# A change to a kernel

A Trainium2 kernel in Tile for eight cores. Each change is traced through the code before it is run; then its result is given, and at the end why.

## The inputs

From the reference program:

~~~python
D_MODEL = 1024
BATCH = 1
SEQ = 512
DEPTH = 1
HEAD_DIM = 64
A_HEADS = 6
A_BRANCHES = ((128, 1), (512, 4), (2048, 16))
B_HEADS = 4
B_KEY_DIM = 32
B_VAL_DIM = 64
B_GATE_RANK = 16
B_GATE_TAU = 16.0
B_CHUNK = 16
C_HEADS = 6
C_BLOCK = 256
C_TOPK = 3
C_QCHUNK = 16
REL_BUCKETS = 32
REL_MAX_DIST = 2048
D_FF = 4 * D_MODEL
EPS = 1e-6
NEG_INF = -1e30
A_WIDTH = A_HEADS * HEAD_DIM
B_QK = B_HEADS * B_KEY_DIM
B_WIDTH = B_HEADS * B_VAL_DIM
C_WIDTH = C_HEADS * HEAD_DIM
MIX_WIDTH = A_WIDTH + B_WIDTH + C_WIDTH
IN_SIZES = (A_WIDTH, A_WIDTH, A_WIDTH, B_QK, B_QK, B_WIDTH, B_WIDTH, B_GATE_RANK, C_WIDTH, C_WIDTH, C_WIDTH)
IN_WIDTH = sum(IN_SIZES)
kernel_name = "hybrid_dilated_gla_moba_block"
_drawn_inputs = setup_float32
def setup_float32(seed: int = 0) -> dict:
    key = jax.random.key(0)
    ks = jax.random.split(key, 14)
    f32 = jnp.float32
    nrm = lambda k, shape, s: (jax.random.normal(k, shape, f32) * s)
    return {
        "x": nrm(ks[0], (BATCH, SEQ, D_MODEL), 1.0),
        "norm1_w": 1.0 + nrm(ks[1], (DEPTH, D_MODEL), 0.02),
        "w_in": nrm(ks[2], (DEPTH, D_MODEL, IN_WIDTH), D_MODEL ** -0.5),
        "gla_w_a2": nrm(ks[3], (DEPTH, B_GATE_RANK, B_QK), B_GATE_RANK ** -0.5),
        "gla_b_a": nrm(ks[4], (DEPTH, B_QK), 0.1),
        "gla_norm_w": 1.0 + nrm(ks[5], (DEPTH, B_WIDTH), 0.02),
        "w_out": nrm(ks[6], (DEPTH, MIX_WIDTH, D_MODEL), MIX_WIDTH ** -0.5),
        "norm2_w": 1.0 + nrm(ks[7], (DEPTH, D_MODEL), 0.02),
        "w_ff1": nrm(ks[8], (DEPTH, D_MODEL, D_FF), D_MODEL ** -0.5),
        "w_ff2": nrm(ks[9], (DEPTH, D_FF, D_MODEL), D_FF ** -0.5),
        "rel_bias": nrm(ks[10], (REL_BUCKETS, A_HEADS + C_HEADS), 0.2),
        "final_norm_w": 1.0 + nrm(ks[11], (D_MODEL,), 0.02),
    }
def setup_float32(seed=0):
    import zlib
    import numpy as np
    out = dict(_drawn_inputs(seed))
    spreads = {}
    factors = {'norm1_w': 3.58,
     'gla_b_a': 4.015,
     'gla_norm_w': 8.0,
     'norm2_w': 10.307,
     'final_norm_w': 8.026,
     'rel_bias': 3.944}
    for name, (base, spread) in spreads.items():
        noise = np.random.default_rng([zlib.crc32(name.encode()), seed]).standard_normal(out[name].shape)
        drawn = base * np.exp(spread * noise) if base else spread * noise
        out[name] = __import__('jax').numpy.asarray(drawn.astype(out[name].dtype))
    for name, factor in factors.items():
        out[name] = (out[name] * factor).astype(out[name].dtype)
    return out
def setup_inputs():
    return {k: jnp.asarray(v).astype(jnp.bfloat16) for k, v in setup_float32(0).items()}
~~~

## The kernel

This version passes the check below.

~~~python
import math
import ml_dtypes
import numpy as np
import concourse.bass as bass
from concourse import mybir
F32 = mybir.dt.float32
BF = mybir.dt.bfloat16
AF = mybir.ActivationFunctionType
ALU = mybir.AluOpType
AX = mybir.AxisListType
EPS = 1e-6
NEG = -1e30
NB = 768
T0 = 511
GROUPS = [list(range(8))]
def input_shard_spec():
    cores = ("core_a", "core_b", "hbm")
    return {
        "w_ff1": (None, None, cores),
        "w_ff2": (None, cores, None),
    }
def _bucket(d):
    n = np.maximum(d, 0)
    exact = 16
    logv = np.log(np.maximum(n, 1).astype(np.float32) / np.float32(exact)) / np.float32(math.log(2048 / exact))
    large = np.minimum(exact + (logv.astype(np.float32) * np.float32(exact)).astype(np.int32), 31)
    return np.where(n < exact, n, large)
def _line_table():
    d = T0 - np.arange(NB)
    b = _bucket(d)
    tab = np.zeros((36, NB), np.float32)
    ok = d >= 0
    for i in range(NB):
        if ok[i]:
            tab[b[i], i] = 1.0
    cnt = (d <= 128).astype(np.int32) + ((d % 4 == 0) & (d // 4 <= 128)) + ((d % 16 == 0) & (d // 16 <= 128))
    cnt = np.where(ok, cnt, 0)
    tab[32] = np.where(ok & (cnt == 0), NEG, 0.0)
    tab[33] = np.where(ok, 0.0, NEG)
    lnc = np.where(cnt > 0, np.log(np.maximum(cnt, 1)), 0.0).astype(np.float32)
    hi = lnc.astype(ml_dtypes.bfloat16).astype(np.float32)
    tab[34] = hi
    tab[35] = lnc - hi
    flags = np.zeros((4, 12), np.float32)
    flags[0, :6] = 1.0
    flags[1, :] = 1.0
    flags[2, :6] = 1.0
    flags[3, :6] = 1.0
    return tab, flags
def _decay_tables():
    s = np.arange(128)[:, None]
    t = np.arange(128)[None, :]
    W = np.zeros((128, 9, 128), np.float32)
    M = np.zeros((128, 8, 128), np.float32)
    for l in range(7):
        half = 1 << l
        right = (t // half) % 2 == 1
        ref = (t // half) * half
        W[:, l] = np.where(right, (s >= ref) & (s <= t), (s > t) & (s < ref + half))
        j, i = s, t
        M[:, l] = ((j // (2 * half)) == (i // (2 * half))) & ((j // half) % 2 == 0) & ((i // half) % 2 == 1)
    W[:, 7] = s > t
    W[:, 8] = s <= t
    M[:, 7] = s == t
    return W / 16.0, M
def kernel(tc, ins, outs):
    nc = tc.nc
    bf = lambda a: np.ascontiguousarray(a).astype(ml_dtypes.bfloat16)
    tab, flags = _line_table()
    W, M = _decay_tables()
    early = np.zeros((128, 256), np.float32)
    early[:, :128] = np.eye(128)
    early[:, 128:] = np.eye(128)[::-1]
    sel = np.zeros((128, 2, 32), np.float32)
    for i in range(2):
        for p in range(128):
            sel[p, i, 16 * i + p % 16] = 1.0
    hv = np.zeros((2, 128, 5), np.float32)
    for h in range(2):
        hv[h, :, 0] = (1 - h) / 16.0
        hv[h, :, 1] = h / 16.0
        hv[h, :, 2] = 1.0
        hv[h, 96:, 2] = h
        hv[h, :, 3] = h
    quad = np.zeros((128, 128), np.float32)
    for p in range(128):
        for c in range(4):
            quad[p, p % 32 + 32 * c] = 1.0 / 1024
    d_early = nc.inline_tensor(bf(early), name="c_early")
    d_tab = nc.inline_tensor(bf(tab), name="c_tab")
    d_flags = nc.inline_tensor(bf(flags), name="c_flags")
    d_w = nc.inline_tensor(bf(W.reshape(128, -1)), name="c_w")
    d_m = nc.inline_tensor(bf(M.reshape(128, -1)), name="c_m")
    d_sel = nc.inline_tensor(bf(sel.reshape(128, -1)), name="c_sel")
    d_hv = nc.inline_tensor(bf(hv), name="c_hv")
    d_quad = nc.inline_tensor(quad, name="c_quad")
    d_line = nc.dram_tensor("line_scratch", [12, NB], BF)
    from contextlib import ExitStack
    with ExitStack() as es:
        cst = es.enter_context(tc.sbuf_pool(name="cst", bufs=1))
        wk = es.enter_context(tc.sbuf_pool(name="wk", bufs=3))
        pp = es.enter_context(tc.psum_pool(name="pp", bufs=8))
        def bank(dt=F32, w=512):
            return pp.tile([128, w], dt, name="bank", tag="bank")
        def fl(ap):
            s = "abcdef"[: len(ap.shape) - 1]
            return ap.rearrange(f"p {' '.join(s)} -> p ({' '.join(s)})")
        V_, A_, G_, T_ = nc.vector, nc.scalar, nc.gpsimd, nc.tensor
        mm = T_.matmul
        win = ins["w_in"][0].rearrange("(k p) c -> p k c", p=128)
        xin = ins["x"][0].rearrange("(s p) c -> p s c", p=128)
        es.enter_context(tc.manual_schedule())
        A_.add_instruction(mybir.InstLoadActFuncSet(name=nc.get_next_instruction_name(), act_func_set_id=6, ins=[], outs=[]))
        q, a, g = nc.sync, nc.scalar, nc.gpsimd
        cE = cst.tile([128, 256], BF, name="cE")
        xs = cst.tile([128, 4, 1024], BF, name="xs")
        wr = cst.tile([16, 128], BF, name="wr")
        rel = cst.tile([36, 12], BF, name="rel")
        ctab = cst.tile([36, NB], BF, name="ctab")
        a.dma_start(out=wr[0:8, :], in_=ins["norm1_w"][0].rearrange("(k p) -> k p", p=128))
        q.dma_start(out=xs[:, 0, :], in_=xin[:, 0, :])
        a.dma_start(out=cE[:], in_=d_early[:])
        for s in range(1, 4):
            q.dma_start(out=xs[:, s, :], in_=xin[:, s, :])
        ident = cE[:, 0:128]
        flip = cE[:, 128:256]
        a.dma_start(out=wr[8:16, :], in_=ins["norm2_w"][0].rearrange("(k p) -> k p", p=128))
        a.dma_start(out=rel[0:32, :], in_=ins["rel_bias"][:])
        a.dma_start(out=rel[32:36, :], in_=d_flags[:])
        a.dma_start(out=ctab[:], in_=d_tab[:])
        pid = q.partition_id()
        m = q.snap(pid // 2)
        own = q.snap(pid * 64 + ((pid + 2) // 8) * 1552)
        wg = cst.tile([128, 8, 112], BF, name="wg")
        wh = cst.tile([128, 8, 96], BF, name="wh")
        wkk = cst.tile([128, 8, 128], BF, name="wkk")
        wv = cst.tile([128, 8, 256], BF, name="wv")
        q.dma_start(out=wg[:, :, 64:96], in_=win[:, :, bass.ds(1280 + m * 32, 32)])
        q.dma_start(out=wg[:, :, 96:112], in_=win[:, :, 1920:1936])
        q.dma_start(out=wg[:, :, 0:64], in_=win[:, :, bass.ds(own, 64)])
        q.dma_start(out=wh[:, :, 64:96], in_=win[:, :, bass.ds(1152 + m * 32, 32)])
        q.dma_start(out=wh[:, :, 0:64], in_=win[:, :, bass.ds(2064 + m * 64, 64)])
        q.dma_start(out=wkk[:, :, 0:64], in_=win[:, :, bass.ds(384 + own, 64)])
        q.dma_start(out=wkk[:, :, 64:128], in_=win[:, :, bass.ds(2448 + m * 64, 64)])
        cW = cst.tile([128, 9, 128], BF, name="cW")
        q.dma_start(out=fl(cW[:]), in_=d_w[:])
        q.dma_start(out=wv[:, :, 0:64], in_=win[:, :, bass.ds(768 + own, 64)])
        q.dma_start(out=wv[:, :, 64:128], in_=win[:, :, bass.ds(2832 + m * 64, 64)])
        q.dma_start(out=wv[:, :, 128:192], in_=win[:, :, bass.ds(1408 + m * 64, 64)])
        q.dma_start(out=wv[:, :, 192:256], in_=win[:, :, bass.ds(1664 + m * 64, 64)])
        warm = cst.tile([128, 512], BF, name="warm")
        V_.memset(warm[:], 0.0)
        epsc = cst.tile([128, 1], F32, name="epsc")
        V_.memset(epsc[:], EPS)
        Qx = cst.tile([128, 4, 128], BF, name="Qx")
        V_.memset(Qx[:], 0.0)
        gpid = g.partition_id()
        gm = g.snap(gpid // 2)
        gpar = g.snap(gpid % 2)
        tpar = T_.snap(T_.partition_id() % 2)
        vpid = V_.partition_id()
        vh = V_.snap(vpid % 2)
        vo_ = V_.snap(1 - vpid % 2)
        apid = A_.partition_id()
        ah = A_.snap(apid % 2)
        ao_ = A_.snap(1 - apid % 2)
        wa2 = cst.tile([16, 32], BF, name="wa2")
        g.dma_start(out=wa2[:], in_=ins["gla_w_a2"][0][:, bass.ds(gm * 32, 32)])
        bA = cst.tile([128, 32], BF, name="bA")
        bv = ins["gla_b_a"][:, bass.ds(gm * 32, 32)]
        g.dma_start(out=bA[:], in_=bass.AP(bv.tensor, bv.offset, [[0, 128], [1, 32]]))
        chv = cst.tile([128, 5], BF, name="chv")
        g.dma_start(out=chv[:], in_=d_hv[bass.ds(gpar, 1)].rearrange("o p c -> (o p) c"))
        nw = cst.tile([128, 64], BF, name="nw")
        nv = ins["gla_norm_w"][:, bass.ds(gm * 64, 64)]
        g.dma_start(out=nw[:], in_=bass.AP(nv.tensor, nv.offset, [[0, 128], [1, 64]]))
        def heat(n):
            if n:
                b = bank()
                for _ in range(n):
                    mm(b[:], warm[:, 0:128], warm[:], start=True, stop=True)
        heat(6)
        xT = cst.tile([128, 8, 4, 128], BF, name="xT")
        ssq = cst.tile([128, 4], F32, name="ssq")
        w12 = cst.tile([128, 16], F32, name="w12")
        wps = bank()
        mm(wps[:, 0:8], wr[0:8, :], ident[0:8, 0:8], start=True, stop=True)
        V_.tensor_copy(w12[:, 0:8], wps[:, 0:8])
        w1b = w12[:, 0:6].unsqueeze(2)
        def square(s):
            junk = wk.tile([128, 1024], BF, name="junk")
            A_.activation(junk[:], xs[:, s, :], AF.Square, scale=1.0 / 32, accum_out=ssq[:, s : s + 1])
        square(0)
        for s in range(4):
            b = bank(BF, 1024)
            for k in range(8):
                T_.transpose(b[:, 128 * k : 128 * k + 128], xs[:, s, 128 * k : 128 * k + 128], ident)
            V_.tensor_tensor(
                xT[:, 0:6, s, :], b[:, 0:768].rearrange("p (k t) -> p k t", k=6), w1b.to_broadcast([128, 6, 128]), op=ALU.mult
            )
            for k in (6, 7):
                A_.activation(xT[:, k, s, :], b[:, 128 * k : 128 * k + 128], AF.Copy, scale=w12[:, k : k + 1])
            if s < 2:
                square(s + 1)
        square(3)
        lsb = cst.tile([12, NB], BF, name="lsb")
        for c0, c1 in ((0, 512), (512, NB)):
            b = bank()
            mm(b[0:12, 0 : c1 - c0], rel[:], ctab[:, c0:c1], start=True, stop=True)
            V_.tensor_copy(lsb[:, c0:c1], b[0:12, 0 : c1 - c0])
        q.dma_start(out=d_line[:], in_=lsb[:])
        biasO = cst.tile([128, 512], BF, name="biasO")
        biasS = cst.tile([128, 512], BF, name="biasS")
        cM = cst.tile([128, 8, 128], BF, name="cM")
        q.dma_start(out=fl(cM[:]), in_=d_m[:])
        q.dma_start(out=biasS[:], in_=bass.AP(d_line, (8 + m) * NB + 128 - (pid % 2) * 128, [[1, 128], [1, 512]]))
        q.dma_start(out=biasO[:], in_=bass.AP(d_line, pid * NB, [[1, 128], [1, 512]]))
        wo = cst.tile([128, 8, 1024], BF, name="wo")
        wout = ins["w_out"][0]
        q.dma_start(out=wo[64:128, 0:4, :], in_=wout[768:1024].rearrange("(k p) c -> p k c", p=64))
        q.dma_start(out=wo[0:64, 0:6, :], in_=wout[0:384].rearrange("(k p) c -> p k c", p=64))
        q.dma_start(out=wo[0:64, 6:8, :], in_=wout[640:768].rearrange("(k p) c -> p k c", p=64))
        q.dma_start(out=wo[64:128, 4:8, :], in_=wout[384:640].rearrange("(k p) c -> p k c", p=64))
        xr = cst.tile([64, 1024], BF, name="xr")
        xb = ins["x"][0].rearrange("(b g q t) c -> b g q t c", b=2, g=2, q=4, t=32)
        sb = q.snap(pid // 4)
        sq = q.snap(pid % 4)
        for gg in range(2):
            q.dma_start(
                out=xr[32 * gg : 32 * gg + 32, :],
                in_=xb[bass.ds(sb, 1), gg, bass.ds(sq, 1)].rearrange("b q t c -> (b q t) c"),
            )
        wf1 = cst.tile([128, 8, 512], BF, name="wf1")
        f1 = ins["w_ff1"][0].rearrange("(k p) c -> p k c", p=128)
        for c in range(2):
            q.dma_start(out=wf1[:, 4 * c : 4 * c + 4, :], in_=f1[:, 4 * c : 4 * c + 4, :])
        wf2 = cst.tile([128, 4, 1024], BF, name="wf2")
        f2 = ins["w_ff2"][0].rearrange("(k p) c -> p k c", p=128)
        for c in range(2):
            q.dma_start(out=wf2[:, 2 * c : 2 * c + 2, :], in_=f2[:, 2 * c : 2 * c + 2, :])
        cS = cst.tile([128, 2, 32], BF, name="cS")
        q.dma_start(out=fl(cS[:]), in_=d_sel[:])
        cP = cst.tile([128, 128], F32, name="cP")
        q.dma_start(out=cP[:], in_=d_quad[:])
        fw = cst.tile([128, 256], BF, name="fw")
        fwd = ins["final_norm_w"]
        for c in range(4):
            q.dma_start(out=fw[32 * c : 32 * c + 32, :], in_=bass.AP(fwd, 256 * c, [[0, 32], [1, 256]]))
        rstd = cst.tile([128, 4], F32, name="rstd")
        A_.activation(rstd[:], ssq[:], AF.Ln, bias=epsc[:])
        A_.activation(rstd[:], rstd[:], AF.Exp, scale=-0.5)
        rhl = cst.tile([128, 2, 4], BF, name="rhl")
        V_.tensor_copy(rhl[:, 0, :], rstd[:])
        V_.tensor_tensor(rhl[:, 1, :], rstd[:], rhl[:, 0, :], op=ALU.subtract)
        gps = bank()
        for k in range(8):
            mm(gps[0:112, :], wg[:, k, :], fl(xT[:, k]), start=k == 0, stop=k == 7)
        baT = cst.tile([16, 512], BF, name="baT")
        A_.copy(baT[:], gps[96:112, :])
        hps = bank()
        xTh = xT[:].rearrange("p k (j h) t -> p k j h t", j=2)
        for k in range(8):
            mm(hps[0:96, 0:256], wh[:, k, :], xTh[:, k, :, bass.ds(tpar, 1), :].rearrange("p j o t -> p (j o) t"), start=k == 0, stop=k == 7)
        rb = bank()
        for s in range(4):
            for c in range(2):
                mm(
                    rb[:, 128 * s : 128 * s + 128], rhl[:, c, s : s + 1].to_broadcast([128, 128]), ident, start=c == 0, stop=c == 1
                )
        zps = bank()
        for s in range(4):
            mm(zps[:, 32 * s : 32 * s + 32], baT[:, 128 * s : 128 * s + 128], wa2[:], start=True, stop=True)
        rsb = cst.tile([128, 4, 128], F32, name="rsb")
        rsbf = fl(rsb[:])
        A_.copy(rsbf[:, 0:256], rb[:, 0:256])
        V_.tensor_copy(rsbf[:, 256:512], rb[:, 256:512])
        kps = bank()
        for k in range(8):
            mm(kps[:], wkk[:, k, :], fl(xT[:, k]), start=k == 0, stop=k == 7)
        def half(ap, hreg):
            return ap.rearrange("p (j h t) -> p j h t", j=2, h=2)[:, :, bass.ds(hreg, 1), :].rearrange("p j o t -> p (j o) t")
        def tile_of(ap, j, hreg):
            return ap.rearrange("p (j h t) -> p j h t", j=2, h=2)[:, j, bass.ds(hreg, 1), :].rearrange("p o t -> p (o t)")
        zr = cst.tile([128, 4, 32], F32, name="zr")
        for s in range(4):
            V_.scalar_tensor_tensor(zr[:, s, :], zps[:, 32 * s : 32 * s + 32], rstd[:, s : s + 1], bA[:], op0=ALU.mult, op1=ALU.add)
        lz = cst.tile([128, 128], F32, name="lz")
        A_.activation(lz[:], fl(zr[:]), AF.Abs)
        A_.activation(lz[:], lz[:], AF.Exp, scale=-1.0)
        A_.activation(lz[:], lz[:], AF.Ln, bias=1.0)
        BkP = cst.tile([128, 128], BF, name="BkP")
        BqP = cst.tile([64, 128], BF, name="BqP")
        QT = cst.tile([128, 4, 128], BF, name="QT")
        KT = cst.tile([128, 512], BF, name="KT")
        la = cst.tile([128, 128], BF, name="la")
        for gq in range(4):
            hr = vh if gq < 2 else vo_
            V_.tensor_tensor(
                BkP[32 * gq : 32 * gq + 32, :], tile_of(gps[64:96, :], gq % 2, hr), tile_of(rsbf[64:96, :], gq % 2, hr), op=ALU.mult
            )
        for o, hr in ((0, vh), (1, vo_)):
            V_.scalar_tensor_tensor(
                la[:, 64 * o : 64 * o + 64].rearrange("p (j c) -> p j c", j=2),
                half(fl(zr[:]), hr), 0.0, half(lz[:], hr), op0=ALU.min, op1=ALU.subtract,
            )
        V_.scalar_tensor_tensor(
            QT[64:128, 0:2, ::-1], hps[0:64, 0:256].rearrange("p (j t) -> p j t", j=2), 0.125, half(rsbf[0:64, :], vh),
            op0=ALU.mult, op1=ALU.mult,
        )
        V_.tensor_tensor(KT[:], kps[:], rsbf, op=ALU.mult)
        V_.scalar_tensor_tensor(
            QT[0:64, :, ::-1], gps[0:64, :].rearrange("p (s t) -> p s t", s=4), 0.125, rsb[0:64], op0=ALU.mult, op1=ALU.mult
        )
        for j in range(2):
            V_.scalar_tensor_tensor(
                BqP[32 * j : 32 * j + 32, :], hps[64:96, 128 * j : 128 * j + 128], 32.0**-0.5, tile_of(rsbf[64:96, :], j, vh),
                op0=ALU.mult, op1=ALU.mult,
            )
        cWf = fl(cW[:])
        d0, d1, d2 = bank(), bank(), bank()
        mm(d0[0:64, :], la[:, 0:64], cWf[:, 0:512], start=True, stop=True)
        mm(d1[0:64, 0:384], la[:, 0:64], cWf[:, 512:896], start=True, stop=True)
        mm(d2[:, 0:256], la[:], cWf[:, 896:1152], start=True, stop=True)
        pairs = {0: ((2, 0), (3, 1)), 1: ((0, 4),), 2: ((0, 1), (3, 1)), 3: ((0, 4),)}
        for gq in range(4):
            rows = slice(32 * gq, 32 * gq + 32)
            for n, (src, col) in enumerate(pairs[gq]):
                mm(
                    d2[rows, 256:257], la[:, 32 * src : 32 * src + 32], chv[:, col : col + 1],
                    start=n == 0, stop=n == len(pairs[gq]) - 1, tile_position=(0, 32 * gq),
                )
        G = cst.tile([64, 7, 128], BF, name="G")
        Gc = cst.tile([128, 2, 128], BF, name="Gc")
        Fe = cst.tile([128, 1], F32, name="Fe")
        A_.activation(fl(G[:, 0:4]), d0[0:64, :], AF.Exp)
        A_.activation(fl(G[:, 4:7]), d1[0:64, 0:384], AF.Exp)
        A_.activation(fl(Gc[:]), d2[:, 0:256], AF.Exp)
        A_.activation(Fe[:], d2[:, 256:257], AF.Exp)
        V = cst.tile([128, 4, 128], BF, name="V")
        VB = cst.tile([128, 4, 64], BF, name="VB")
        Ost = cst.tile([128, 6, 64], BF, name="Ost")
        den = cst.tile([128, 6], F32, name="den")
        rden = cst.tile([128, 6], F32, name="rden")
        nmx = cst.tile([128, 6], F32, name="nmx")
        units = [("s", 1, 512), ("o", 3, 512), ("s", 0, 256), ("o", 2, 384), ("o", 1, 256), ("o", 0, 128)]
        sbank = {}
        ss = {}
        Lt, Pt, PTt = {}, {}, {}
        opb = []
        def uS(u):
            kind, t, n = units[u]
            if u < 5:
                sbank[u] = bank()
            bk, c0 = (sbank[u], 0) if u < 5 else (sbank[3], 384)
            r0 = 64 if kind == "s" else 0
            ss[u] = bk[:, c0 : c0 + n]
            mm(ss[u], QT[r0 : r0 + 64, t, :], KT[r0 : r0 + 64, 0:n], start=True, stop=True)
        def uX(u):
            kind, t, n = units[u]
            bt = (biasS if kind == "s" else biasO)[:, 512 - n : 512]
            Lt[u] = wk.tile([128, 512], F32, name="L")
            V_.tensor_tensor_reduce(
                out=Lt[u][:, 0:n], in0=ss[u], in1=bt, scale=-1.0, scalar=3.0e38, op0=ALU.add, op1=ALU.min, accum_out=nmx[:, u : u + 1]
            )
            Pt[u] = wk.tile([128, 512], BF, name="P")
            A_.activation(Pt[u][:, 0:n], Lt[u][:, 0:n], AF.Exp, scale=-1.0, bias=nmx[:, u : u + 1], accum_out=den[:, u : u + 1])
        def uT(u, eng=None):
            kind, t, n = units[u]
            b = bank(BF, 1024)
            for kb in range(n // 128):
                T_.transpose(b[:, 128 * kb : 128 * kb + 128], Pt[u][:, 128 * kb : 128 * kb + 128], ident)
            PTt[u] = wk.tile([128, 512], BF, name="PT")
            if eng is A_:
                A_.copy(PTt[u][:, 0:n], b[:, 0:n])
            else:
                V_.tensor_copy(PTt[u][:, 0:n], b[:, 0:n])
        def uO(u):
            kind, t, n = units[u]
            if not opb:
                opb.append(bank())
            o = opb[0][:, 64 * u : 64 * u + 64]
            v0 = 64 if kind == "s" else 0
            nb = n // 128
            for kb in range(nb):
                mm(o, PTt[u][:, 128 * kb : 128 * kb + 128], V[:, kb, v0 : v0 + 64], start=kb == 0, stop=kb == nb - 1)
            V_.reciprocal(rden[:, u : u + 1], den[:, u : u + 1])
            A_.activation(Ost[:, u, :], o, AF.Copy, scale=rden[:, u : u + 1])
        Kd = cst.tile([64, 7, 128], BF, name="Kd")
        Qd = cst.tile([64, 7, 128], BF, name="Qd")
        Fv = cst.tile([128, 2], F32, name="Fv")
        Kt = cst.tile([128, 128], BF, name="Kt")
        K1 = cst.tile([128, 128], BF, name="K1")
        K0 = cst.tile([128, 128], BF, name="K0")
        Am = cst.tile([128, 2, 8, 128], BF, name="Am")
        Ax = cst.tile([128, 4, 128], BF, name="Ax")
        def values():
            vps = bank()
            for s in range(4):
                for k in range(8):
                    mm(vps[:, 128 * s : 128 * s + 128], xT[:, k, s, :], wv[:, k, 0:128], start=k == 0, stop=k == 7)
            for s in range(4):
                A_.activation(V[:, s, :], vps[:, 128 * s : 128 * s + 128], AF.Copy, scale=rstd[:, s : s + 1])
        rr = cst.tile([128, 2, 64], BF, name="rr")
        def values_b():
            bps = bank()
            for s in range(4):
                for k in range(8):
                    mm(bps[:, 64 * s : 64 * s + 64], xT[:, k, s, :], wv[:, k, 128:192], start=k == 0, stop=k == 7)
            for j in range(2):
                for k in range(8):
                    lt = xTh[:, k, j, bass.ds(tpar, 1), :].rearrange("p o t -> p (o t)")
                    mm(bps[:, 256 + 64 * j : 320 + 64 * j], lt, wv[:, k, 192:256], start=k == 0, stop=k == 7)
            for s in range(4):
                hs = ah if s % 2 == 0 else ao_
                A_.activation(
                    VB[:].rearrange("p (o j) c -> p o j c", o=2)[:, bass.ds(hs, 1), s // 2, :].rearrange("p o c -> p (o c)"),
                    bps[:, 64 * s : 64 * s + 64], AF.Copy, scale=rstd[:, s : s + 1],
                )
            V_.tensor_tensor(
                rr[:], bps[:, 256:384].rearrange("p (j c) -> p j c", j=2),
                rstd[:].rearrange("p (j h) -> p j h", j=2)[:, :, bass.ds(vh, 1)].to_broadcast([128, 2, 64]), op=ALU.mult,
            )
        def levels(j):
            r = slice(32 * j, 32 * j + 32)
            for lg in range(2):
                b = bank()
                for l2 in range(4):
                    l = 4 * lg + l2
                    kk = Kd[r, l, :] if l < 7 else BkP[r, :]
                    qq = Qd[r, l, :] if l < 7 else BqP[r, :]
                    mm(b[:, 128 * l2 : 128 * l2 + 128], kk, qq, start=True, stop=True)
                V_.tensor_tensor(
                    Am[:, j, 4 * lg : 4 * lg + 4], b[:].rearrange("p (a b) -> p a b", a=4), cM[:, 4 * lg : 4 * lg + 4], op=ALU.mult
                )
        def cross():
            b = bank()
            mm(b[:, 0:384], K1[:], fl(Qx[:, 0:3]), start=True, stop=True)
            mm(b[:, 384:512], K0[:], Qx[:, 3], start=True, stop=True)
            A_.copy(fl(Ax[:]), b[:])
        uS(0)
        uS(1)
        uX(0)
        values()
        V_.tensor_tensor(Kd[:], G[:], BkP[0:64].unsqueeze(1).to_broadcast([64, 7, 128]), op=ALU.mult)
        V_.tensor_tensor(Qd[:], G[:], BqP[:].unsqueeze(1).to_broadcast([64, 7, 128]), op=ALU.mult)
        G_.tensor_tensor(Fv[:, 0:1], Fe[:], chv[:, 2:3], op=ALU.mult)
        G_.tensor_copy(Fv[:, 1:2], chv[:, 3:4])
        for o0, blk, j in ((0, 0, 1), (64, 1, 1), (96, 2, 1), (64, 3, 0)):
            G_.tensor_tensor(Qx[o0 : o0 + 32, blk, :], BqP[32 * j : 32 * j + 32, :], Gc[32 * j : 32 * j + 32, 1, :], op=ALU.mult)
        uX(1)
        uS(2)
        values_b()
        levels(0)
        uT(0)
        uX(2)
        levels(1)
        V_.tensor_tensor(Kt[:], BkP[:], Gc[:, 0, :], op=ALU.mult)
        V_.tensor_scalar(K1[:], Kt[:], Fv[:, 0:1], None, op0=ALU.mult)
        V_.tensor_scalar(K0[:], Kt[:], Fv[:, 1:2], None, op0=ALU.mult)
        uO(0)
        uT(1)
        uS(3)
        uS(5)
        uX(3)
        cross()
        er = cst.tile([128, 2, 64], F32, name="er")
        V_.tensor_scalar(er[:], rr[:], -1.0, 80.0, op0=ALU.mult, op1=ALU.min)
        A_.activation(er[:], er[:], AF.Exp)
        A_.activation(er[:], er[:], AF.Ln, bias=1.0)
        A_.activation(er[:], er[:], AF.Exp, scale=-1.0)
        sg = cst.tile([128, 2, 64], F32, name="sg")
        V_.tensor_tensor(sg[:], rr[:], nw[:].unsqueeze(1).to_broadcast([128, 2, 64]), op=ALU.mult)
        V_.tensor_tensor(sg[:], sg[:], er[:], op=ALU.mult)
        uO(1)
        uT(2)
        uS(4)
        uX(4)
        ob = bank()
        for j in range(2):
            terms = [(Am[:, j, l, :], j) for l in range(8)]
            terms += [(Ax[:, 0, :], 0), (Ax[:, 1, :], 2), (Ax[:, 2, :], 3)] if j == 1 else [(Ax[:, 3, :], 2)]
            for n, (lt, s) in enumerate(terms):
                mm(ob[:, 64 * j : 64 * j + 64], lt, VB[:, s, :], start=n == 0, stop=n == len(terms) - 1)
        bss = cst.tile([128, 2], F32, name="bss")
        for j in range(2):
            junk = wk.tile([128, 64], BF, name="junk2")
            A_.activation(junk[:], ob[:, 64 * j : 64 * j + 64], AF.Square, scale=0.125, accum_out=bss[:, j : j + 1])
        uO(2)
        OT0 = cst.tile([64, 2, 256], BF, name="OT0")
        OT2 = cst.tile([128, 2, 256], BF, name="OT2")
        uT(3)
        ts = bank()
        for j in range(2):
            mm(ts[0:64, 128 * j : 128 * j + 128], Ost[:, 2 - 2 * j, :], flip, start=True, stop=True)
        A_.copy(OT2[64:128, 0, :], ts[0:64, 0:256])
        uX(5)
        brs = cst.tile([128, 2], F32, name="brs")
        A_.activation(brs[:], bss[:], AF.Ln, bias=epsc[:])
        A_.activation(brs[:], brs[:], AF.Exp, scale=-0.5)
        uT(4)
        uO(3)
        yB = cst.tile([128, 2, 64], BF, name="yB")
        for j in range(2):
            V_.scalar_tensor_tensor(
                yB[:, j, :], ob[:, 64 * j : 64 * j + 64], brs[:, j : j + 1], sg[:, j, :], op0=ALU.mult, op1=ALU.mult
            )
        uT(5)
        uO(4)
        tb = bank()
        for j in range(2):
            mm(tb[0:64, 128 * j : 128 * j + 128], yB[:, j, :], ident, start=True, stop=True)
        A_.copy(OT2[64:128, 1, :], tb[0:64, 0:256])
        uO(5)
        to = bank()
        for t, u in ((3, 1), (2, 3), (1, 4), (0, 5)):
            mm(to[0:64, 128 * t : 128 * t + 128], Ost[:, u, :], flip, start=True, stop=True)
        wps = bank()
        mm(wps[:, 0:16], wr[:], ident[0:16, 0:16], start=True, stop=True)
        ov = OT0[:].rearrange("p g (j t) -> p j g t", j=2)
        tv = to[0:64, :].rearrange("p (j g t) -> p j g t", j=2, g=2)
        A_.copy(ov[:, 1], tv[:, 1])
        V_.tensor_copy(ov[:, 0], tv[:, 0])
        V_.tensor_copy(w12[:, 8:16], wps[:, 8:16])
        mixT = cst.tile([128, 512], BF, name="mixT")
        U = [cst.tile([128, 8, 2, 64], BF, name=f"U{c}") for c in range(4)]
        rec = [cst.tile([128, 1024], BF, name=f"rec{i}") for i in range(4)]
        gath = [cst.tile([32, 8, 1024], BF, name=f"gath{i}") for i in range(2)]
        with tc.collective(
            replica_groups=GROUPS,
            shared_outs=[mixT[:], *(u[:] for u in U), *(r[:] for r in rec), *(r[:] for r in gath)],
            sems=13,
        ) as cc:
            sm = cc.sems
            ex = cc.remote_dma_broadcast_einops
            ex(mixT[64:128, 0:256].rearrange("p (R t) -> p R t", R=8), OT2[64:128, 0, :], remote_sem=sm[1], rearrange="R p (S t) -> S p R t")
            ex(mixT[0:64, :].rearrange("p (R g t) -> p R g t", R=8, g=2), OT0[:], remote_sem=sm[2], rearrange="R p g (S t) -> S p R g t")
            ex(mixT[64:128, 256:512].rearrange("p (R t) -> p R t", R=8), OT2[64:128, 1, :], remote_sem=sm[0], rearrange="R p (S t) -> S p R t")
            cc.wait_inc(sm[1], 16, acquire=[mixT[64:128, 0:256]])
            cc.wait_inc(sm[2], 16, acquire=[mixT[0:64, :]])
            cc.wait_inc(sm[0], 16, acquire=[mixT[64:128, 256:512]])
            x2b = cst.tile([128, 8, 64], BF, name="x2b")
            uTl = [cst.tile([128, 2, 64], BF, name=f"uT{c}") for c in range(4)]
            for c in range(4):
                x2 = bank()
                for c2 in range(2):
                    ct = 2 * c + c2
                    o = x2[:, 64 * c2 : 64 * c2 + 64]
                    cols = slice(128 * ct, 128 * ct + 128)
                    mm(o, xr[:, cols], ident[0:64, 0:64], start=True, stop=False)
                    for k in range(8):
                        mm(o, wo[:, k, cols], mixT[:, 64 * k : 64 * k + 64], start=False, stop=k == 7)
                xv = x2[:, 0:128].rearrange("p (a b) -> p a b", a=2)
                V_.tensor_tensor(
                    uTl[c][:], xv, w12[:, 8 + 2 * c : 10 + 2 * c].unsqueeze(2).to_broadcast([128, 2, 64]), op=ALU.mult
                )
                A_.copy(x2b[:, 2 * c : 2 * c + 2, :], xv)
                ex(U[c][:], uTl[c][:], remote_sem=sm[3 + c], repeat="R p c t -> S p R c t")
            for c in range(4):
                cc.wait_inc(sm[3 + c], 16, acquire=[U[c][:]])
            xt = bank()
            for ct in range(8):
                c4 = ct // 2
                for gg in range(2):
                    o0 = 256 * gg + 128 * (ct % 2)
                    mm(
                        xt[32 * c4 : 32 * c4 + 32, o0 : o0 + 128], x2b[:, ct, 32 * gg : 32 * gg + 32], ident,
                        start=True, stop=True, tile_position=(0, 32 * c4),
                    )
            x2t = cst.tile([128, 2, 256], F32, name="x2t")
            V_.tensor_copy(fl(x2t[:]), xt[:])
            s2 = cst.tile([128, 2], F32, name="s2")
            for gg in range(2):
                jk = wk.tile([128, 256], BF, name="jk")
                A_.activation(jk[:], x2t[:, gg, :], AF.Square, accum_out=s2[:, gg : gg + 1])
            RT = cst.tile([128, 4, 512], BF, name="RT")
            zs = [bank() for _ in range(4)]
            for c in range(4):
                for ft in range(4):
                    for k2 in range(2):
                        k = 2 * c + k2
                        mm(zs[ft][:], wf1[:, k, 128 * ft : 128 * ft + 128], U[c][:, :, k2, :], start=k == 0, stop=k == 7)
            for ft in range(4):
                rl = wk.tile([128, 512], BF, name="rl")
                A_.activation(
                    rl[:].rearrange("p (i r a) -> p r i a", i=4, r=8), zs[ft][:].rearrange("p (r i a) -> p r i a", r=8, i=4), AF.Relu
                )
                V_.tensor_tensor(RT[:, ft, :], rl[:], rl[:], op=ALU.mult)
            sp2 = bank()
            mm(sp2[:, 0:2], cP[:], s2[:], start=True, stop=True)
            rs2 = cst.tile([128, 2], F32, name="rs2")
            V_.tensor_scalar(rs2[:], sp2[:, 0:2], EPS, None, op0=ALU.add)
            V_.reciprocal(rs2[:], rs2[:])
            od = outs[0][0].rearrange("(b g q t) c -> g b t q c", b=2, g=2, q=4, t=32)
            yps = {}
            def ff2(i):
                st = wk.tile([128, 1024], BF, name="st")
                for c in range(2):
                    b = bank()
                    for ft in range(4):
                        mm(b[:], RT[:, ft, 128 * i : 128 * i + 128], wf2[:, ft, 512 * c : 512 * c + 512], start=ft == 0, stop=ft == 3)
                    if c == 0:
                        V_.tensor_copy(st[:, 0:512], b[:])
                    else:
                        A_.copy(st[:, 512:1024], b[:])
                ex(rec[i][:], st[:], remote_sem=sm[7 + i], rearrange="R (S a) f -> S (R a) f")
                cc.wait_inc(sm[7 + i], 16, acquire=[rec[i][:]])
            def reduce(gg):
                yp = yps[gg] = bank()
                for ii in range(2):
                    for c4 in range(4):
                        mm(
                            yp[32 * c4 : 32 * c4 + 32, 0:256], cS[:, ii, :], rec[2 * gg + ii][:, 256 * c4 : 256 * c4 + 256],
                            start=ii == 0, stop=ii == 1, tile_position=(0, 32 * c4),
                        )
            def final(gg):
                yp = yps[gg]
                vo = cst.tile([128, 256], F32, name=f"vo{gg}")
                V_.scalar_tensor_tensor(vo[:], yp[:, 0:256], rs2[:, gg : gg + 1], x2t[:, gg, :], op0=ALU.mult, op1=ALU.add)
                s3 = cst.tile([128, 1], F32, name=f"s3{gg}")
                jk = wk.tile([128, 256], BF, name="jk")
                A_.activation(jk[:], vo[:], AF.Square, accum_out=s3[:])
                vf = cst.tile([128, 256], F32, name=f"vf{gg}")
                V_.tensor_tensor(vf[:], vo[:], fw[:], op=ALU.mult)
                mm(yp[:, 256:257], cP[:], s3[:], start=True, stop=True)
                r3 = cst.tile([128, 1], F32, name=f"r3{gg}")
                A_.activation(r3[:], yp[:, 256:257], AF.Ln, bias=epsc[:])
                A_.activation(r3[:], r3[:], AF.Exp, scale=-0.5)
                fo = cst.tile([32, 1024], BF, name=f"fo{gg}")
                for c4 in range(4):
                    rows = slice(32 * c4, 32 * c4 + 32)
                    d = fo[:, 256 * c4 : 256 * c4 + 256]
                    if c4 % 2 == 0:
                        V_.tensor_scalar(d, vf[rows, :], r3[rows, :], None, op0=ALU.mult)
                    else:
                        A_.activation(d, vf[rows, :], AF.Copy, scale=r3[rows, :])
                ex(gath[gg][:], fo[:], remote_sem=sm[11 + gg], repeat="R p f -> S p R f")
                cc.wait_inc(sm[11 + gg], 16, acquire=[gath[gg][:]])
                for b2 in range(2):
                    eng = q if b2 == 0 else a
                    eng.dma_start(out=od[gg, b2], in_=gath[gg][:, 4 * b2 : 4 * b2 + 4, :])
            ff2(0)
            ff2(1)
            ff2(2)
            ff2(3)
            reduce(0)
            final(0)
            reduce(1)
            final(1)
~~~

## The check

Each version is built for the chip and then run in the instruction-level simulator with its race detector on. The run must end, and the outputs must be finite and agree with the reference within bounds. A version can fail by a data race, a semaphore race, a deadlock, NaN or inf, wrong values, a read of memory that it has not written, or a refusal by the build. The simulator fills memory that was never written with NaN and refuses most reads of bytes that still belong to an earlier tile. Tile gives a tile its slot at its first write; tiles of one tag take their slots in the order in which the code first writes them, while other ready work may be reordered; a deadlock over slots is found when the kernel is built.

## Change 1, to the kernel above

~~~diff
--- before.py
+++ after.py
@@ -68,9 +68,10 @@
     bf = lambda a: np.ascontiguousarray(a).astype(ml_dtypes.bfloat16)
     tab, flags = _line_table()
     W, M = _decay_tables()
-    early = np.zeros((128, 256), np.float32)
+    early = np.zeros((128, 268), np.float32)
     early[:, :128] = np.eye(128)
-    early[:, 128:] = np.eye(128)[::-1]
+    early[:, 128:256] = np.eye(128)[::-1]
+    early[32:36, 256:268] = flags
     sel = np.zeros((128, 2, 32), np.float32)
     for i in range(2):
         for p in range(128):
@@ -88,7 +89,6 @@
             quad[p, p % 32 + 32 * c] = 1.0 / 1024
     d_early = nc.inline_tensor(bf(early), name="c_early")
     d_tab = nc.inline_tensor(bf(tab), name="c_tab")
-    d_flags = nc.inline_tensor(bf(flags), name="c_flags")
     d_w = nc.inline_tensor(bf(W.reshape(128, -1)), name="c_w")
     d_m = nc.inline_tensor(bf(M.reshape(128, -1)), name="c_m")
     d_sel = nc.inline_tensor(bf(sel.reshape(128, -1)), name="c_sel")
@@ -112,10 +112,10 @@
         es.enter_context(tc.manual_schedule())
         A_.add_instruction(mybir.InstLoadActFuncSet(name=nc.get_next_instruction_name(), act_func_set_id=6, ins=[], outs=[]))
         q, a, g = nc.sync, nc.scalar, nc.gpsimd
-        cE = cst.tile([128, 256], BF, name="cE")
+        cE = cst.tile([128, 268], BF, name="cE")
         xs = cst.tile([128, 4, 1024], BF, name="xs")
         wr = cst.tile([16, 128], BF, name="wr")
-        rel = cst.tile([36, 12], BF, name="rel")
+        rel = cst.tile([32, 12], BF, name="rel")
         ctab = cst.tile([36, NB], BF, name="ctab")
         a.dma_start(out=wr[0:8, :], in_=ins["norm1_w"][0].rearrange("(k p) -> k p", p=128))
         q.dma_start(out=xs[:, 0, :], in_=xin[:, 0, :])
@@ -124,10 +124,9 @@
             q.dma_start(out=xs[:, s, :], in_=xin[:, s, :])
         ident = cE[:, 0:128]
         flip = cE[:, 128:256]
-        a.dma_start(out=wr[8:16, :], in_=ins["norm2_w"][0].rearrange("(k p) -> k p", p=128))
-        a.dma_start(out=rel[0:32, :], in_=ins["rel_bias"][:])
-        a.dma_start(out=rel[32:36, :], in_=d_flags[:])
-        a.dma_start(out=ctab[:], in_=d_tab[:])
+        a.dma_start(out=rel[:], in_=ins["rel_bias"][:])
+        g.dma_start(out=ctab[:], in_=d_tab[:])
+        g.dma_start(out=wr[8:16, :], in_=ins["norm2_w"][0].rearrange("(k p) -> k p", p=128))
         pid = q.partition_id()
         m = q.snap(pid // 2)
         own = q.snap(pid * 64 + ((pid + 2) // 8) * 1552)
@@ -157,7 +156,6 @@
         gpid = g.partition_id()
         gm = g.snap(gpid // 2)
         gpar = g.snap(gpid % 2)
-        tpar = T_.snap(T_.partition_id() % 2)
         vpid = V_.partition_id()
         vh = V_.snap(vpid % 2)
         vo_ = V_.snap(1 - vpid % 2)
@@ -180,12 +178,10 @@
                 for _ in range(n):
                     mm(b[:], warm[:, 0:128], warm[:], start=True, stop=True)
         heat(6)
+        tpar = T_.snap(T_.partition_id() % 2)
         xT = cst.tile([128, 8, 4, 128], BF, name="xT")
         ssq = cst.tile([128, 4], F32, name="ssq")
         w12 = cst.tile([128, 16], F32, name="w12")
-        wps = bank()
-        mm(wps[:, 0:8], wr[0:8, :], ident[0:8, 0:8], start=True, stop=True)
-        V_.tensor_copy(w12[:, 0:8], wps[:, 0:8])
         w1b = w12[:, 0:6].unsqueeze(2)
         def square(s):
             junk = wk.tile([128, 1024], BF, name="junk")
@@ -195,6 +191,10 @@
             b = bank(BF, 1024)
             for k in range(8):
                 T_.transpose(b[:, 128 * k : 128 * k + 128], xs[:, s, 128 * k : 128 * k + 128], ident)
+            if s == 0:
+                wps = bank()
+                mm(wps[:, 0:8], wr[0:8, :], ident[0:8, 0:8], start=True, stop=True)
+                V_.tensor_copy(w12[:, 0:8], wps[:, 0:8])
             V_.tensor_tensor(
                 xT[:, 0:6, s, :], b[:, 0:768].rearrange("p (k t) -> p k t", k=6), w1b.to_broadcast([128, 6, 128]), op=ALU.mult
             )
@@ -202,12 +202,22 @@
                 A_.activation(xT[:, k, s, :], b[:, 128 * k : 128 * k + 128], AF.Copy, scale=w12[:, k : k + 1])
             if s < 2:
                 square(s + 1)
-        square(3)
+        junk = wk.tile([128, 1024], BF, name="junk")
+        V_.tensor_tensor_reduce(
+            out=junk[:], in0=xs[:, 3, :], in1=xs[:, 3, :], scale=1.0 / 1024, scalar=0.0, op0=ALU.mult, op1=ALU.add, accum_out=ssq[:, 3:4]
+        )
+        rstd = cst.tile([128, 4], F32, name="rstd")
+        A_.activation(rstd[:], ssq[:], AF.Ln, bias=epsc[:])
+        A_.activation(rstd[:], rstd[:], AF.Exp, scale=-0.5)
+        rhl = cst.tile([128, 2, 4], BF, name="rhl")
+        V_.tensor_copy(rhl[:, 0, :], rstd[:])
+        V_.tensor_tensor(rhl[:, 1, :], rstd[:], rhl[:, 0, :], op=ALU.subtract)
         lsb = cst.tile([12, NB], BF, name="lsb")
         for c0, c1 in ((0, 512), (512, NB)):
             b = bank()
-            mm(b[0:12, 0 : c1 - c0], rel[:], ctab[:, c0:c1], start=True, stop=True)
-            V_.tensor_copy(lsb[:, c0:c1], b[0:12, 0 : c1 - c0])
+            mm(b[0:12, 0 : c1 - c0], rel[:], ctab[0:32, c0:c1], start=True, stop=False)
+            mm(b[0:12, 0 : c1 - c0], cE[32:36, 256:268], ctab[32:36, c0:c1], start=False, stop=True, tile_position=(32, 0))
+            A_.copy(lsb[:, c0:c1], b[0:12, 0 : c1 - c0])
         q.dma_start(out=d_line[:], in_=lsb[:])
         biasO = cst.tile([128, 512], BF, name="biasO")
         biasS = cst.tile([128, 512], BF, name="biasS")
@@ -246,12 +256,6 @@
         fwd = ins["final_norm_w"]
         for c in range(4):
             q.dma_start(out=fw[32 * c : 32 * c + 32, :], in_=bass.AP(fwd, 256 * c, [[0, 32], [1, 256]]))
-        rstd = cst.tile([128, 4], F32, name="rstd")
-        A_.activation(rstd[:], ssq[:], AF.Ln, bias=epsc[:])
-        A_.activation(rstd[:], rstd[:], AF.Exp, scale=-0.5)
-        rhl = cst.tile([128, 2, 4], BF, name="rhl")
-        V_.tensor_copy(rhl[:, 0, :], rstd[:])
-        V_.tensor_tensor(rhl[:, 1, :], rstd[:], rhl[:, 0, :], op=ALU.subtract)
         gps = bank()
         for k in range(8):
             mm(gps[0:112, :], wg[:, k, :], fl(xT[:, k]), start=k == 0, stop=k == 7)
@@ -416,22 +420,27 @@
                     VB[:].rearrange("p (o j) c -> p o j c", o=2)[:, bass.ds(hs, 1), s // 2, :].rearrange("p o c -> p (o c)"),
                     bps[:, 64 * s : 64 * s + 64], AF.Copy, scale=rstd[:, s : s + 1],
                 )
+            return bps
+        def gate_r(bps):
             V_.tensor_tensor(
                 rr[:], bps[:, 256:384].rearrange("p (j c) -> p j c", j=2),
                 rstd[:].rearrange("p (j h) -> p j h", j=2)[:, :, bass.ds(vh, 1)].to_broadcast([128, 2, 64]), op=ALU.mult,
             )
-        def levels(j):
+        def levels(j, lg, pool=False):
             r = slice(32 * j, 32 * j + 32)
-            for lg in range(2):
-                b = bank()
-                for l2 in range(4):
-                    l = 4 * lg + l2
-                    kk = Kd[r, l, :] if l < 7 else BkP[r, :]
-                    qq = Qd[r, l, :] if l < 7 else BqP[r, :]
-                    mm(b[:, 128 * l2 : 128 * l2 + 128], kk, qq, start=True, stop=True)
-                V_.tensor_tensor(
-                    Am[:, j, 4 * lg : 4 * lg + 4], b[:].rearrange("p (a b) -> p a b", a=4), cM[:, 4 * lg : 4 * lg + 4], op=ALU.mult
-                )
+            b = bank()
+            for l2 in range(4):
+                l = 4 * lg + l2
+                kk = Kd[r, l, :] if l < 7 else BkP[r, :]
+                qq = Qd[r, l, :] if l < 7 else BqP[r, :]
+                mm(b[:, 128 * l2 : 128 * l2 + 128], kk, qq, start=True, stop=True)
+            d = Am[:, j, 4 * lg : 4 * lg + 4]
+            if pool:
+                At = wk.tile([128, 4, 128], BF, name="At")
+                A_.copy(fl(At[:]), b[:])
+                G_.tensor_tensor(d, At[:], cM[:, 4 * lg : 4 * lg + 4], op=ALU.mult)
+            else:
+                V_.tensor_tensor(d, b[:].rearrange("p (a b) -> p a b", a=4), cM[:, 4 * lg : 4 * lg + 4], op=ALU.mult)
         def cross():
             b = bank()
             mm(b[:, 0:384], K1[:], fl(Qx[:, 0:3]), start=True, stop=True)
@@ -440,7 +449,6 @@
         uS(0)
         uS(1)
         uX(0)
-        values()
         V_.tensor_tensor(Kd[:], G[:], BkP[0:64].unsqueeze(1).to_broadcast([64, 7, 128]), op=ALU.mult)
         V_.tensor_tensor(Qd[:], G[:], BqP[:].unsqueeze(1).to_broadcast([64, 7, 128]), op=ALU.mult)
         G_.tensor_tensor(Fv[:, 0:1], Fe[:], chv[:, 2:3], op=ALU.mult)
@@ -449,32 +457,38 @@
             G_.tensor_tensor(Qx[o0 : o0 + 32, blk, :], BqP[32 * j : 32 * j + 32, :], Gc[32 * j : 32 * j + 32, 1, :], op=ALU.mult)
         uX(1)
         uS(2)
-        values_b()
-        levels(0)
+        values()
+        uX(2)
+        levels(0, 0, True)
+        levels(0, 1)
         uT(0)
-        uX(2)
-        levels(1)
+        levels(1, 0)
+        uT(1)
+        levels(1, 1)
+        uO(0)
+        uS(3)
+        uS(5)
+        uX(3)
         V_.tensor_tensor(Kt[:], BkP[:], Gc[:, 0, :], op=ALU.mult)
         V_.tensor_scalar(K1[:], Kt[:], Fv[:, 0:1], None, op0=ALU.mult)
         V_.tensor_scalar(K0[:], Kt[:], Fv[:, 1:2], None, op0=ALU.mult)
-        uO(0)
-        uT(1)
-        uS(3)
-        uS(5)
-        uX(3)
+        bps = values_b()
+        uO(1)
+        uS(4)
+        uT(2)
+        uX(4)
         cross()
+        gate_r(bps)
         er = cst.tile([128, 2, 64], F32, name="er")
         V_.tensor_scalar(er[:], rr[:], -1.0, 80.0, op0=ALU.mult, op1=ALU.min)
+        uO(2)
+        uT(3)
+        uX(5)
         A_.activation(er[:], er[:], AF.Exp)
         A_.activation(er[:], er[:], AF.Ln, bias=1.0)
         A_.activation(er[:], er[:], AF.Exp, scale=-1.0)
         sg = cst.tile([128, 2, 64], F32, name="sg")
         V_.tensor_tensor(sg[:], rr[:], nw[:].unsqueeze(1).to_broadcast([128, 2, 64]), op=ALU.mult)
-        V_.tensor_tensor(sg[:], sg[:], er[:], op=ALU.mult)
-        uO(1)
-        uT(2)
-        uS(4)
-        uX(4)
         ob = bank()
         for j in range(2):
             terms = [(Am[:, j, l, :], j) for l in range(8)]
@@ -485,32 +499,30 @@
         for j in range(2):
             junk = wk.tile([128, 64], BF, name="junk2")
             A_.activation(junk[:], ob[:, 64 * j : 64 * j + 64], AF.Square, scale=0.125, accum_out=bss[:, j : j + 1])
-        uO(2)
         OT0 = cst.tile([64, 2, 256], BF, name="OT0")
         OT2 = cst.tile([128, 2, 256], BF, name="OT2")
-        uT(3)
+        uO(3)
+        uT(4)
         ts = bank()
         for j in range(2):
             mm(ts[0:64, 128 * j : 128 * j + 128], Ost[:, 2 - 2 * j, :], flip, start=True, stop=True)
         A_.copy(OT2[64:128, 0, :], ts[0:64, 0:256])
-        uX(5)
         brs = cst.tile([128, 2], F32, name="brs")
         A_.activation(brs[:], bss[:], AF.Ln, bias=epsc[:])
         A_.activation(brs[:], brs[:], AF.Exp, scale=-0.5)
-        uT(4)
-        uO(3)
+        V_.tensor_tensor(sg[:], sg[:], er[:], op=ALU.mult)
+        uT(5)
+        uO(4)
         yB = cst.tile([128, 2, 64], BF, name="yB")
         for j in range(2):
             V_.scalar_tensor_tensor(
                 yB[:, j, :], ob[:, 64 * j : 64 * j + 64], brs[:, j : j + 1], sg[:, j, :], op0=ALU.mult, op1=ALU.mult
             )
-        uT(5)
-        uO(4)
+        uO(5)
         tb = bank()
         for j in range(2):
             mm(tb[0:64, 128 * j : 128 * j + 128], yB[:, j, :], ident, start=True, stop=True)
         A_.copy(OT2[64:128, 1, :], tb[0:64, 0:256])
-        uO(5)
         to = bank()
         for t, u in ((3, 1), (2, 3), (1, 4), (0, 5)):
             mm(to[0:64, 128 * t : 128 * t + 128], Ost[:, u, :], flip, start=True, stop=True)
~~~

### Trace

1. The diff in order.
- `early` and `cE` widen from 256 to 268 columns; `flags` goes to rows 32-35, columns 256-267. `d_flags` is gone and `rel` shrinks to [32, 12].
- The loads of `ctab` and `wr[8:16]` move from the `a` queue to `g`.
- `tpar` moves behind `heat(6)`; the `wps`/`w12` block moves into trip s=0.
- `square(3)` becomes a Vector `tensor_tensor_reduce`; `rstd`/`rhl` move up.
- The line-table matmul splits in two in one `bank`; `lsb` is copied by ScalarE.
- `gate_r` leaves `values_b`; `levels(j, lg, pool)` gains tag `At` and a GpSimd multiply.
- The attention units, `values`, `values_b`, `cross`, `er`, `sg` and `yB` are reordered.

2. Constants. `d_early` is [128, 268], the same shape as `cE`, so `a.dma_start(out=cE[:], in_=d_early[:])` fills every byte. `ident` and `flip` keep columns 0-127 and 128-255, and `early[:, 128:256]` holds the flipped identity. `flags` is (4, 12), which matches rows 32:36 by 12 columns. Closed.

3. `wr[0:8]` is written on `a` and `wr[8:16]` on `g`, disjoint partitions. `mm(wps[:, 0:8], wr[0:8, :], ...)` reads the first half only; the late `mm(wps[:, 0:16], wr[:], ...)` reads both under the same name, so Tile makes it wait for both DMAs. `ctab` comes from one DMA, 36 rows, no cast. GpSimd may issue a plain load. Closed.

4. Is `w12` written before it is read? In trip s=0 the transposes fill `b`, then `wps` is a second bank, `V_.tensor_copy(w12[:, 0:8], ...)` writes, and only then do `w1b.to_broadcast` and the ScalarE `scale=w12[:, k:k+1]` read. Trips 1 to 3 read the same bytes. Writer precedes readers in every trip.

5. Squares. `square(0)`, then `square(1)` and `square(2)` from s=0 and s=1, write `ssq[:, 0:3]`. The reduce computes x·x·(1/1024), summed from 0.0, into `ssq[:, 3:4]`; the ScalarE form is (x/32)², the same mean. `uX` uses the same operation with a scale of -1 applied before the min, which fits this order of scale and accumulate. The accumulator is F32 and both inputs start at partition 0. `rstd` reads all four columns afterwards. Closed.

6. The line table. The lines are
`mm(b[0:12, 0 : c1 - c0], rel[:], ctab[0:32, c0:c1], start=True, stop=False)`
`mm(b[0:12, 0 : c1 - c0], cE[32:36, 256:268], ctab[32:36, c0:c1], start=False, stop=True, tile_position=(32, 0))`.
Algebraically the sum over 32 plus 4 rows equals the former sum over 36. The first sets the written bits of columns 0-511 (trip two, 0-255), the second adds. Operands both start at partition 32, matching the row of `tile_position`. The values are right if the two run one after the other.

7. Do they? The first has K=32 at partitions 0-31, M=12: row group 0. The second has K=4 at partitions 32-35: row group 1. Both write output partitions 0-11 of one bank, 512 columns in trip one and 256 in trip two. The Trainium skill's PSUM page says that different row tiles may not access one PSUM bank at the same time, that software must keep them apart, and that two TensorE writes from different row tiles of one tiling mode into one bank and quadrant raise the collision error at 4 or more columns. The TensorE page says that matmuls in different row groups start about 4 ns apart and run concurrently. A 512-column stream lasts over 200 ns, so the two overlap.

8. Is there a wait between them? Both are on the TensorE queue, and no other engine's instruction stands between. Tile gives two TensorE instructions in one bank queue order only. No line adds a semaphore. In the second trip a new `bank()` is used, but the pair inside it again shares a bank. The suspicion stands.

9. Do other matmuls of the kernel share a bank over row tiles? `levels` uses rows 0-31 for j=0 and 32-63 for j=1, but each call takes its own `bank()`. `uS(3)` and `uS(5)` share `sbank[3]`, both with `r0 = 0`. In the x2 loop K=64 and K=128 both start at row 0, so they overlap in rows and cannot run side by side. The disjoint-row pair in one bank is new here. One uncertainty remains: whether the first, which has no `tile_position`, is placed as a 32-row tile; the later `Kd[r, ...]` operands at partition 32 without `tile_position` indicate that placement follows the operands' shape and start.

10. `levels(0, 0, True)`: ScalarE copies PSUM to `At` in SBUF, GpSimd multiplies SBUF by SBUF. No PSUM operand on GpSimd; the mask is 0 or 1, so the bf16 rounding is unchanged. `Am[:, j, 4*lg : 4*lg+4]` is covered for (0,0), (0,1), (1,0), (1,1) before `ob` reads.

11. Slots. Tag `P` has 3: `uX(0..2)` hold three, `uT(0)` and `uT(1)` release two before `uX(3)`; `uT(2)` precedes `uX(4)`, `uT(3)` precedes `uX(5)`. `PT`: `uT(0)`, `uT(1)`, then `uO(0)`, `uO(1)` before `uT(2)`. Banks at `cross`: `opb`, `sbank[3]` (until `uX(5)`), `bps` (until `gate_r`), score 4, the `uT(2)` bank and the cross bank, six of 8; each reader sits ahead of the next blocked write. No cycle appears.

12. Moved reads: `Kt`, `K1`, `K0` precede `cross`; `values` precedes `uO(0)`; `VB` precedes `ob`; `gate_r` precedes `er`; the second `sg` product follows `er` and precedes `yB`. All ordered. `At` adds 3 KiB and `cE` 24 bytes, small.

13. Weighing: everything except step 7 closes. The pair in the line table, two row tiles in one bank and quadrant with nothing ordering them, is met early and on every schedule if the first matmul is a 32-row tile. The forecast is a PSUM bank conflict reported as a race; the remaining doubt is the placement and whether the detector reports two writes of one engine.

Verdict before the run: it fails with a data race (chance of passing: 36 in 100).

### Result

The version failed with a data race.

~~~text
concourse.bass_interp.WorkerRaceCondition: Worker process crashed during simulation: 1 (exit code 1), 2 (exit code 1), 3 (exit code 1), 4 (exit code 1), 5 (exit code 1), 6 (exit code 1), 7 (exit code 1), 8 (exit code 1)
Worker 1 raised bass_rust.PsumBankConflict: PSUM bank conflict (core 0): PE WRITE(bank_237) and the earlier PE WRITE(bank_237) both use PSUM bank 4, partitions 0-31, and nothing orders them: the earlier instruction is PE instruction #80 and engine PE is only synchronized with PE instructions through #0. PSUM collision: two Tensor Engine matmuls from different row tiles (stationary operands at SBUF partitions 0 and 32, tiling mode 32x32) write the same PSUM bank quadrant (partitions 0-11 and 0-11) without ordering. The PE array runs different row tiles of one tiling mode concurrently; on trn2 t [cut]
Prior Instruction I-238 :  PE Matmult wait:S[DMASW0_88]>=16 out=[dt.float32@bank_237_set:[[512, 12], [1, 512]]] in=[dt.bfloat16@ctab_110_set:[[768, 32], [1, 512]], dt.bfloat16@rel_109_set:[[12, 32], [1, 12]]] start_tensor_calc=True stop_tensor_calc=False tile_size=(32, 32) tile_position=(0, 0) ldweights=False  layer=timed_kernel
Current Instruction I-239 :  PE Matmult out=[dt.float32@bank_237_set:[[512, 12], [1, 512]]] in=[dt.bfloat16@ctab_110_set+24576:[[768, 4], [1, 512]], dt.bfloat16@cE_106_set+8832:[[268, 4], [1, 12]]] start_tensor_calc=False stop_tensor_calc=True tile_size=(32, 32) tile_position=(32, 0) ldweights=False  update:S[PE_88]+=2 layer=timed_kernel
Prior Instruction Traceback:
File "kernel.py", line 218, in kernel
mm(b[0:12, 0 : c1 - c0], rel[:], ctab[0:32, c0:c1], start=True, stop=False)
~~~

## Trying a fix

Step 7 found it: I-238 (`rel[:]`, tile_position (0, 0)) and I-239 (`cE[32:36, 256:268]`, (32, 0)) are 32x32 row tiles writing partitions 0-11 of bank 4 unordered. One 36-row stationary operand needs only one matmul; Vector can fill its last four rows from `cE`.

~~~diff
--- before.py
+++ after.py
@@ -116,5 +116,5 @@
         xs = cst.tile([128, 4, 1024], BF, name="xs")
         wr = cst.tile([16, 128], BF, name="wr")
-        rel = cst.tile([32, 12], BF, name="rel")
+        rel = cst.tile([36, 12], BF, name="rel")
         ctab = cst.tile([36, NB], BF, name="ctab")
         a.dma_start(out=wr[0:8, :], in_=ins["norm1_w"][0].rearrange("(k p) -> k p", p=128))
@@ -125,5 +125,5 @@
         ident = cE[:, 0:128]
         flip = cE[:, 128:256]
-        a.dma_start(out=rel[:], in_=ins["rel_bias"][:])
+        a.dma_start(out=rel[0:32, :], in_=ins["rel_bias"][:])
         g.dma_start(out=ctab[:], in_=d_tab[:])
         g.dma_start(out=wr[8:16, :], in_=ins["norm2_w"][0].rearrange("(k p) -> k p", p=128))
@@ -213,9 +213,9 @@
         V_.tensor_copy(rhl[:, 0, :], rstd[:])
         V_.tensor_tensor(rhl[:, 1, :], rstd[:], rhl[:, 0, :], op=ALU.subtract)
+        V_.tensor_copy(rel[32:36, :], cE[32:36, 256:268])
         lsb = cst.tile([12, NB], BF, name="lsb")
         for c0, c1 in ((0, 512), (512, NB)):
             b = bank()
-            mm(b[0:12, 0 : c1 - c0], rel[:], ctab[0:32, c0:c1], start=True, stop=False)
-            mm(b[0:12, 0 : c1 - c0], cE[32:36, 256:268], ctab[32:36, c0:c1], start=False, stop=True, tile_position=(32, 0))
+            mm(b[0:12, 0 : c1 - c0], rel[:], ctab[:, c0:c1], start=True, stop=True)
             A_.copy(lsb[:, c0:c1], b[0:12, 0 : c1 - c0])
         q.dma_start(out=d_line[:], in_=lsb[:])
~~~

Each trip now has a single matmul with both operands at partition 0, so no second row tile remains in its bank, and the separate flags load stays removed. The DMA and the Vector copy fill disjoint rows of `rel`, both before its first read; the copy starts at partition 32 on both sides. The remaining risk is a fault hidden behind the early stop, in the reordered attention part; recounting its banks and the tags `P` and `PT` shows no cycle. Chance of passing: 87 in 100.

The patched version passed the check.

The run confirms that one 36-row matmul per bank passes and that no second fault lay behind the first; the patched version was not run on a chip. The patch cures the fault and keeps the flags inside `cE`. It gives up the direct read of `cE[32:36, 256:268]`: both line-table matmuls now also wait for a Vector copy, written behind the two `rhl` operations and so behind `rstd`. Nothing in the data requires that place.

## Why change 1 failed

The rule is in the Trainium skill's PSUM page: TensorE writes from different row tiles of one tiling mode into one bank and quadrant need ordering from software, and queue order does not supply it. Before change 1 a single 36-row matmul wrote each bank of the line table, so no second row tile existed there. A chip would be harmed: the same page measured the collision error for such writes at 4 or more columns, and these write 512 and 256.

The trace in hindsight. Steps 7 and 8 decided it. The result settles the doubts left in steps 9 and 13: a matmul without an explicit `tile_position` was placed as a 32-row tile by its operands, and the detector does report two writes of one engine.

Step 11 is false at "Banks at `cross`: `opb`, `sbank[3]` (until `uX(5)`), `bps` (until `gate_r`), score 4, the `uT(2)` bank and the cross bank, six of 8": `uT(2)` and `uX(4)` are written before `cross()` and already read the `uT(2)` bank and `sbank[4]`, so the banks with readers still to come are `opb`, `sbank[3]`, `bps` and the cross bank, four. No cycle follows from either count, and the patched version built and passed with that order.

To carry over. When one matmul is split along its contraction into accumulating parts, check the start partitions of the parts: short parts starting in different 32-row groups become different row tiles, and those of one tiling mode may not write one PSUM bank and quadrant without ordering. The same holds for any two matmuls of one tiling mode placed in different row tiles, whether or not they accumulate into the same columns.
